# A change to a kernel

A Trainium2 kernel in Tile for eight cores. Each change is traced through the code before it is run; then its result is given, and at the end why.

## The inputs

From the reference program:

~~~python
D_MODEL = 1024
BATCH = 1
SEQ = 512
DEPTH = 1
N_HEADS = 8
HEAD_DIM = 64
N_KV_GROUPS = 2
HEADS_PER_GROUP = N_HEADS // N_KV_GROUPS
ATTN_WIDTH = N_HEADS * HEAD_DIM
KV_WIDTH = N_KV_GROUPS * HEAD_DIM
CMP_BLOCK = 32
CMP_STRIDE = 16
CMP_HIDDEN = 128
SEL_BLOCK = 64
SEL_TOP = 16
WINDOW = 512
Q_CHUNK = 64
FORCE_BONUS = 1.0e4
NEG_INF = -1.0e30
CONV_CH = 512
CONV_WIDTH = 31
FFN_DIM = 2816
FFN_CONV_WIDTH = 3
NORM_EPS = 1e-6
IN_SIZES = (ATTN_WIDTH, KV_WIDTH, KV_WIDTH, KV_WIDTH, KV_WIDTH, KV_WIDTH, KV_WIDTH,
            3 * N_HEADS, 2 * CONV_CH, 2 * D_MODEL)
N_IN = sum(IN_SIZES)
kernel_name = "hybrid_nsa_conformer_convffn"
_drawn_inputs = setup_float32
def setup_float32(seed: int = 0) -> dict:
    key = jax.random.key(0)
    keys = jax.random.split(key, 32)
    counter = [0]
    f32 = jnp.float32
    def nxt():
        k = keys[counter[0]]
        counter[0] += 1
        return k
    def dense(shape, fan_in):
        return jax.random.normal(nxt(), shape, f32) * fan_in ** -0.5
    def gain(shape):
        return 1.0 + 0.05 * jax.random.normal(nxt(), shape, f32)
    def small(shape, scale=0.02):
        return scale * jax.random.normal(nxt(), shape, f32)
    L = DEPTH
    return {
        "x": jax.random.normal(nxt(), (BATCH, SEQ, D_MODEL), f32),
        "norm1_g": gain((L, D_MODEL)),
        "w_in": dense((L, D_MODEL, N_IN), D_MODEL),
        "cmp_pe_k": small((L, CMP_BLOCK, HEAD_DIM), 0.1),
        "cmp_pe_v": small((L, CMP_BLOCK, HEAD_DIM), 0.1),
        "cmp_k_w1": dense((L, CMP_BLOCK * HEAD_DIM, CMP_HIDDEN), CMP_BLOCK * HEAD_DIM),
        "cmp_k_w2": dense((L, CMP_HIDDEN, HEAD_DIM), CMP_HIDDEN),
        "cmp_v_w1": dense((L, CMP_BLOCK * HEAD_DIM, CMP_HIDDEN), CMP_BLOCK * HEAD_DIM),
        "cmp_v_w2": dense((L, CMP_HIDDEN, HEAD_DIM), CMP_HIDDEN),
        "w_attn_br": dense((L, ATTN_WIDTH, D_MODEL), ATTN_WIDTH),
        "conv_dw_w": dense((L, CONV_WIDTH, CONV_CH), CONV_WIDTH),
        "conv_dw_b": small((L, CONV_CH)),
        "conv_ln_g": gain((L, CONV_CH)),
        "conv_ln_b": small((L, CONV_CH)),
        "w_conv_br": dense((L, CONV_CH, D_MODEL), CONV_CH),
        "w_out": dense((L, D_MODEL, D_MODEL), D_MODEL),
        "norm2_g": gain((L, D_MODEL)),
        "ffn_w_up": dense((L, D_MODEL, 2 * FFN_DIM), D_MODEL),
        "ffn_dw_w": dense((L, FFN_CONV_WIDTH, 2 * FFN_DIM), FFN_CONV_WIDTH),
        "ffn_dw_b": small((L, 2 * FFN_DIM)),
        "ffn_w_down": dense((L, FFN_DIM, D_MODEL), FFN_DIM),
        "final_g": gain((D_MODEL,)),
    }
def setup_float32(seed=0):
    import zlib
    import numpy as np
    out = dict(_drawn_inputs(seed))
    spreads = {}
    factors = {'cmp_pe_k': 42.055,
     'cmp_pe_v': 3.037,
     'conv_dw_b': 3.883,
     'conv_ln_g': 2.867,
     'conv_ln_b': 8.0,
     'ffn_dw_b': 4.175,
     'cmp_k_w1': 2.701}
    for name, (base, spread) in spreads.items():
        noise = np.random.default_rng([zlib.crc32(name.encode()), seed]).standard_normal(out[name].shape)
        drawn = base * np.exp(spread * noise) if base else spread * noise
        out[name] = __import__('jax').numpy.asarray(drawn.astype(out[name].dtype))
    for name, factor in factors.items():
        out[name] = (out[name] * factor).astype(out[name].dtype)
    return out
def setup_inputs():
    return {k: jnp.asarray(v).astype(jnp.bfloat16) for k, v in setup_float32(0).items()}
~~~

## The kernel

This version passes the check below.

~~~python
import numpy as np
import concourse.bass as bass
from concourse import mybir
from concourse.libnrt import PhysicalAddress
from concourse.masks import make_identity
from concourse.replica_groups import get_dma_mask_from_physical, logical_to_physical_core_id
BF = mybir.dt.bfloat16
F32 = mybir.dt.float32
ACT = mybir.ActivationFunctionType
ALU = mybir.AluOpType
AX = mybir.AxisListType
GROUPS = [list(range(8))]
EPS = 1e-6
NEG = -1.0e30
def input_shard_spec():
    return {}
def kernel(tc, ins, outs):
    nc = tc.nc
    V, S, P, T = nc.vector, nc.scalar, nc.gpsimd, nc.tensor
    pid = nc.sync.partition_id()
    pidv = nc.vector.partition_id()
    grp = pid // 4
    lq = pid % 4
    x = ins["x"][0]
    w_in = ins["w_in"][0].rearrange("(k p) n -> p k n", p=128)
    out = outs[0][0]
    slope_tab = nc.inline_tensor(np.array([[[2.0 ** -(c + 1)]] * 128 for c in range(8)], np.float32), name="slope_tab")
    SYNC = mybir.DependencyInfo(mybir.DependencyClass.Sync, mybir.DependencyReason.DATA)
    with tc.sbuf_pool(name="c", bufs=1) as cp, tc.sbuf_pool(name="wk", bufs=3) as wk, \
         tc.psum_pool(name="ps", bufs=1) as pp:
        def mm_ps(shape, name, tag="mm", bufs=4):
            return pp.tile(shape, F32, name=name, tag=tag, bufs=bufs)
        def tr_ps(shape, name, dt=BF):
            return pp.tile(shape, dt, name=name, tag="tr", bufs=2)
        def sb(shape, name, dt=BF):
            return cp.tile(shape, dt, name=name)
        def w2k(shape, name, dt=F32):
            return wk.tile(shape, dt, name=name, tag="w2k", bufs=8)
        def ld(out, in_, after=None):
            i = nc.sync.dma_start(out=out, in_=in_)
            if after is not None:
                tc.add_manual_dep(i.ins, after.ins.name, SYNC, reason="keep the DMA queue short")
            return i
        chain = []
        def ldc(out, in_, after=None):
            i = ld(out, in_, after)
            if len(chain) >= 3:
                tc.add_manual_dep(i.ins, chain[-3].ins.name, SYNC, reason="keep the DMA queue short")
            chain.append(i)
            return i
        zT = sb([128, 8, 64], "zT")
        oR = sb([128, 8, 64], "oR")
        gR = [sb([128, 8, 64], f"gR{i}") for i in range(2)]
        hidR = sb([128, 8, 62], "hidR", F32)
        PC = [range(0, 2), range(2, 4), range(4, 8)]
        h2T = [sb([128, len(p), 8, 64], f"h2T{i}") for i, p in enumerate(PC)]
        r2B = sb([128, 8, 64], "r2B", F32)
        dnR = [sb([128, 8, 2, 64], f"dnR{i}") for i in range(4)]
        fin = sb([128, 8, 512], "fin")
        with tc.collective(replica_groups=GROUPS,
                           shared_outs=[zT[0:64], oR[0:64], gR[0][:], gR[1][:], hidR[:], r2B[:]] + [h[:] for h in h2T] + [d[:] for d in dnR] + [fin[:]],
                           sems=17) as cc, tc.manual_schedule():
            sem = list(cc.sems)
            def xchg(dst, src, **kw):
                s = sem.pop(0)
                inc = cc.remote_dma_broadcast_einops(dst, src, remote_sem=s, **kw)
                cc.wait_inc(s, inc, acquire=[dst])
            xr = [wk.tile([128, 1024], BF, name=f"xr{i}", tag="xr", bufs=4) for i in range(4)]
            w_c = sb([128, 8, 2, 64], "w_c")
            w_q = sb([128, 8, 2, 64], "w_q")
            w_v = sb([128, 8, 131], "w_v")
            w_b = sb([128, 8, 2, 64], "w_b")
            w_cv = sb([128, 8, 2, 64], "w_cv")
            w_gm = sb([128, 8, 256], "w_gm")
            g8 = sb([8, 128], "g8")
            slope = sb([128, 1], "slope", F32)
            cw = sb([32, 128], "cw")
            w1 = sb([128, 8, 128], "w1")
            pe8 = sb([8, 128], "pe8")
            w2 = sb([128, 2, 64], "w2")
            vec = sb([24, 128], "vec")
            fw = sb([8, 352], "fw")
            x_own = sb([64, 1024], "x_own")
            w_cb = sb([128, 4, 1024], "w_cb")
            w_at = sb([128, 4, 1024], "w_at")
            w_ot = sb([128, 8, 1024], "w_ot")
            w_up = sb([128, 8, 2, 352], "w_up")
            w_dn = sb([128, 3, 1024], "w_dn")
            ld(xr[0][:], x[0:128, :])
            ld(g8[:], ins["norm1_g"][0].rearrange("(k p) -> k p", p=128))
            ld(xr[1][:], x[128:256, :])
            ld(xr[2][:], x[256:384, :])
            for u in range(2):
                ld(w_c[:, :, u, :], w_in[:, :, bass.ds(grp * 64 + (768 + 256 * u), 64)])
            ld(w_q[:, :, 0, :], w_in[:, :, bass.ds(pid * 64, 64)])
            ld(xr[3][:], x[384:512, :])
            ld(slope[:], slope_tab[bass.ds(pid, 1), :, :].rearrange("o p f -> p (o f)"))
            ld(cw[0:31, 0:64], ins["conv_dw_w"][0][:, bass.ds(pid * 64, 64)])
            ld(cw[31:32, 0:64], ins["conv_dw_b"][0:1, bass.ds(pid * 64, 64)])
            for u in range(2):
                ld(w_v[:, :, 64 * u:64 * u + 64], w_in[:, :, bass.ds(grp * 64 + (896 + 256 * u), 64)])
            ld(w_v[:, :, 128:131], w_in[:, :, bass.ds(pid * 3 + 1280, 3)])
            for u in range(2):
                ld(w_b[:, :, u, :], w_in[:, :, bass.ds(grp * 64 + (512 + 128 * u), 64)])
            for i, nm in enumerate(["k", "v"]):
                ld(pe8[:, 64 * i:64 * i + 64], ins[f"cmp_pe_{nm}"][0][bass.ds(lq * 8, 8), :])
            for u in range(2):
                ld(w_cv[:, :, u, :], w_in[:, :, bass.ds(pid * 64 + (1304 + 512 * u), 64)])
            for i, nm in enumerate(["k", "v"]):
                ld(w1[64 * i:64 * i + 64, :, :], ins[f"cmp_{nm}_w1"][0][bass.ds(lq * 512, 512), :].rearrange("(l d) h -> d l h", d=64))
            w_rows = lambda nm: ins[nm][0].rearrange("(k p) n -> p k n", p=128)
            def ld_rows(t, nm, i, after=None):
                ldc(t[:, i:i + 1, :], w_rows(nm)[:, i:i + 1, :], after)
            def ld_up(i, after=None):
                for av in range(2):
                    ldc(w_up[:, 2 * i:2 * i + 2, av, :], w_rows("ffn_w_up")[:, 2 * i:2 * i + 2, bass.ds(pid * 352 + 2816 * av, 352)], after)
            for i in range(2):
                ldc(w_gm[:, :, 128 * i:128 * i + 128], w_in[:, :, bass.ds(pid * 128 + (2328 + 1024 * (1 - i)), 128)])
            ld(w2[:, 0, :], ins["cmp_k_w2"][0])
            ld(w2[:, 1, :], ins["cmp_v_w2"][0])
            small = [(vec[16:20, :], ins["conv_ln_g"][0].rearrange("(k p) -> k p", p=128)),
                     (vec[20:24, :], ins["conv_ln_b"][0].rearrange("(k p) -> k p", p=128)),
                     (vec[0:8, :], ins["norm2_g"][0].rearrange("(k p) -> k p", p=128)),
                     (vec[8:16, :], ins["final_g"].rearrange("(k p) -> k p", p=128))]
            for av in range(2):
                small.append((fw[4 * av:4 * av + 3, :], ins["ffn_dw_w"][0][:, bass.ds(pid * 352 + 2816 * av, 352)]))
                small.append((fw[4 * av + 3:4 * av + 4, :], ins["ffn_dw_b"][0:1, bass.ds(pid * 352 + 2816 * av, 352)]))
            for i in range(4):
                ld_rows(w_cb, "w_conv_br", i)
                ld(*small[2 * i])
                ld(*small[2 * i + 1])
            ldc(x_own[:], x[bass.ds(pid * 64, 64), :])
            wz = sb([128, 512], "wz")
            V.memset(wz[:], 0.0)
            ident = sb([128, 128], "ident")
            make_identity(nc, ident[:])
            nhalf = sb([128, 4], "nhalf", F32)
            P.memset(nhalf[:], -0.5)
            ones32 = sb([128, 128], "ones32", F32)
            V.memset(ones32[:], 1.0)
            ones = sb([128, 128], "ones")
            V.memset(ones[:], 1.0)
            kcv = sb([128, 544], "kcv")
            V.memset(kcv[:, 512:544], 0.0)
            z2 = sb([128, 544], "z2")
            V.memset(z2[:], 0.0)
            dg = sb([128, 16, 64], "dg")
            V.memset(dg[64:128, 15, :], 0.0)
            dist = w2k([128, 512], "dist")
            P.iota(dist[:], [[1, 512]], base=-384, channel_multiplier=-1, allow_small_or_imprecise_dtypes=True)
            po = pp.tile([64, 512], F32, name="ps_o", tag="acc", bufs=1)
            for w in range(5):
                T.matmul(po[:], lhsT=wz[:, 0:64], rhs=wz[:], start=(w == 0), stop=False)
            ps = tr_ps([128, 8], "ps_g1")
            T.transpose(ps[:], g8[:], ident[0:8, 0:8])
            g1T = sb([128, 8], "g1T", F32)
            V.tensor_copy(g1T[:], ps[:])
            hT = sb([128, 8, 512], "hT")
            ksw = sb([128, 512], "ksw")
            qd = sb([128, 512], "qd")
            vR = sb([128, 4, 128], "vR")
            gt = sb([128, 4, 3], "gt", F32)
            master = sb([128, 512], "master", F32)
            r1 = sb([128, 4], "r1", F32)
            r1h = sb([128, 4], "r1h", F32)
            r1B = sb([128, 512], "r1B", F32)
            psr = pp.tile([128, 512], F32, name="ps_r", tag="u", bufs=1)
            def warm(n):
                for _ in range(n):
                    T.matmul(po[:], lhsT=wz[:, 0:64], rhs=wz[:], start=False, stop=False)
            def xtile(i):
                ps = tr_ps([128, 8, 128], "ps_xt")
                for k in range(8):
                    T.transpose(ps[:, k, :], xr[i][:, 128 * k:128 * k + 128], ident[:])
                V.tensor_tensor(hT[:, :, 128 * i:128 * i + 128], ps[:], g1T[:].unsqueeze(2).broadcast_to([128, 8, 128]), ALU.mult)
            def xscale(i):
                junk = w2k([128, 1024], "junk", BF)
                ss = sb([128, 1], f"ss{i}", F32)
                S.activation(junk[:], xr[i][:], ACT.Square, accum_out=ss[:])
                m = sb([128, 1], f"m1{i}", F32)
                P.tensor_scalar(m[:], ss[:], 1.0 / 1024, EPS, ALU.mult, ALU.add)
                P.tensor_tensor(r1[:, i:i + 1], m[:], nhalf[:, 0:1], ALU.pow)
                d = sb([128, 128], f"d1{i}", F32)
                P.tensor_scalar(d[:], ident[:], r1[:, i:i + 1], None, ALU.mult)
                return d
            def xbcast(i, d):
                T.matmul(psr[:, 128 * i:128 * i + 128], lhsT=ones32[:], rhs=d[:], start=True, stop=True)
            def proj(w, sl, tag="mm", bufs=4, ps=None, ks=range(8)):
                n = sl.stop - sl.start
                if ps is None:
                    ps = mm_ps([128, n], "ps_p", tag, bufs)
                for k in ks:
                    T.matmul(ps[:], lhsT=w(k), rhs=hT[:, k, sl], start=(k == 0), stop=(k == 7))
                return ps
            def pv(h):
                ps = mm_ps([128, 2, 131], "ps_v")
                for kt in range(2):
                    for k in range(8):
                        T.matmul(ps[:, kt, :], lhsT=hT[:, k, 256 * h + 128 * kt:256 * h + 128 * kt + 128], rhs=w_v[:, k, :], start=(k == 0), stop=(k == 7))
                return ps
            def pve(h, ps):
                for kt in range(2):
                    i = 2 * h + kt
                    S.activation(gt[:, i, :], ps[:, kt, 128:131], ACT.Tanh, scale=r1h[:, i:i + 1])
                for kt in range(2):
                    i = 2 * h + kt
                    S.activation(vR[:, i, :], ps[:, kt, 0:128], ACT.Copy, scale=r1[:, i:i + 1])
            lc = lambda k: w_c[:, k, :, :].rearrange("p u c -> p (u c)")
            lqq = lambda k: w_q[:, k, :, :].rearrange("p u c -> p (u c)")
            lb = lambda k: w_b[:, k, :, :].rearrange("p u c -> p (u c)")
            lcv = lambda k: w_cv[:, k, :, :].rearrange("p u c -> p (u c)")
            H = [slice(0, 256), slice(256, 512)]
            FULL = slice(0, 512)
            den = sb([128, 4, 2], "den", F32)
            co = sb([128, 4, 2], "co", F32)
            prs = {}
            def attn_s(i):
                n = 128 * (i + 1)
                pss = []
                for b in range(2):
                    ps = mm_ps([128, 512], "ps_s")
                    T.matmul(ps[:, 0:n], lhsT=qd[64 * b:64 * b + 64, 128 * i:128 * i + 128], rhs=ksw[64 * b:64 * b + 64, 0:n], start=True, stop=True)
                    pss.append(ps)
                return pss
            def attn_x(i, pss, bs=(0, 1)):
                n = 128 * (i + 1)
                for b in bs:
                    sneg = w2k([128, 512], "sneg")
                    nmx = wk.tile([128, 1], F32, name="nmx", bufs=8)
                    V.tensor_tensor_reduce(out=sneg[:, 0:n], in0=pss[b][:, 0:n], in1=master[:, 512 - n:512], scale=-1.0, scalar=3.0e38,
                                           op0=ALU.add, op1=ALU.min, accum_out=nmx[:])
                    pr = wk.tile([128, 512], BF, name="pr", bufs=8)
                    S.activation(pr[:, 0:n], sneg[:, 0:n], ACT.Exp, bias=nmx[:], scale=-1.0, accum_out=den[:, i, b:b + 1])
                    prs[i, b] = pr
            def attn_a(i):
                attn_x(i, attn_s(i))
            def co_a(i, n):
                V.reciprocal(co[:, i:i + n, :], den[:, i:i + n, :])
            def co_b(i, n):
                V.scalar_tensor_tensor(co[:, i:i + n, :], gt[:, i:i + n, 1:3], 1.0, co[:, i:i + n, :], ALU.add, ALU.mult)
            def attn_q(i, b):
                n = 128 * (i + 1)
                pq = wk.tile([128, 512], BF, name="pq", bufs=6)
                V.tensor_scalar(pq[:, 0:n], prs[i, b][:, 0:n], co[:, i, b:b + 1], None, ALU.mult)
                return pq
            def attn_t(i, pqs):
                prT = []
                for b in range(2):
                    pst = tr_ps([128, 4, 128], "ps_pt")
                    for kt in range(i + 1):
                        T.transpose(pst[:, kt, :], pqs[b][:, 128 * kt:128 * kt + 128], ident[:])
                    t = wk.tile([128, 4, 128], BF, name="prT", bufs=8)
                    if b == 0:
                        V.tensor_copy(t[:, 0:i + 1, :], pst[:, 0:i + 1, :])
                    else:
                        S.activation(t[:, 0:i + 1, :], pst[:, 0:i + 1, :], ACT.Copy)
                    prT.append(t)
                return prT
            def attn_c(i, prT):
                for b in range(2):
                    for kt in range(i + 1):
                        T.matmul(po[:, 128 * i:128 * i + 128], lhsT=vR[:, kt, 64 * b:64 * b + 64], rhs=prT[b][:, kt, :], start=False, stop=False)
            xtile(0)
            d0 = xscale(0)
            xtile(1)
            d1 = xscale(1)
            warm(1)
            xtile(2)
            d2 = xscale(2)
            S.activation(w_q[:, :, 1, :], w_q[:, :, 0, :], ACT.Copy)
            V.tensor_scalar(master[:], dist[:], slope[:], None, ALU.mult)
            P.affine_select(master[:], master[:], pattern=[[-1, 512]], base=384, channel_multiplier=1, compare_op=ALU.is_ge, fill=NEG)
            xbcast(0, d0)
            psc0 = proj(lc, H[0])
            xtile(3)
            d3 = xscale(3)
            xbcast(1, d1)
            S.activation(r1B[:, 0:256], psr[:, 0:256], ACT.Copy)
            V.tensor_tensor(ksw[:, H[0]], psc0[:], r1B[:, H[0]], ALU.mult)
            psq0 = proj(lqq, H[0])
            V.scalar_tensor_tensor(qd[:, H[0]], psq0[:], 0.125, r1B[:, H[0]], ALU.mult, ALU.mult)
            P.tensor_scalar(r1h[:], r1[:], 0.5, None, ALU.mult)
            P.tensor_copy(cw[:, 64:128], cw[:, 0:64])
            ps = tr_ps([128, 32], "ps_cw")
            T.transpose(ps[:], cw[:], ident[0:32, 0:32])
            cwT = sb([128, 32], "cwT", F32)
            V.tensor_copy(cwT[:], ps[:])
            psc1 = proj(lc, H[1])
            xbcast(2, d2)
            xbcast(3, d3)
            S.activation(r1B[:, 256:512], psr[:, 256:512], ACT.Copy)
            id2 = sb([128, 64], "id2")
            for hh in range(2):
                P.tensor_scalar(id2[64 * hh:64 * hh + 64, :], ident[64 * hh:64 * hh + 64, 64 * hh:64 * hh + 64], 0.5, None, ALU.mult)
            for hh in range(2):
                n = 16 - hh
                P.tensor_tensor(dg[64 * hh:64 * hh + 64, 0:n, :], id2[64 * hh:64 * hh + 64, :].unsqueeze(1).broadcast_to([64, n, 64]),
                                cwT[64 * hh:64 * hh + 64, hh:31:2].unsqueeze(2).broadcast_to([64, n, 64]), ALU.mult)
            distc = sb([128, 4, 31], "distc", F32)
            P.iota(distc[:], [[-128, 4], [16, 31]], base=31, channel_multiplier=-1, allow_small_or_imprecise_dtypes=True)
            mskc = sb([128, 4, 31], "mskc", F32)
            P.tensor_scalar(mskc[:], distc[:], 0.0, NEG, ALU.is_gt, ALU.mult)
            vrow = sb([128, 4], "vrow", F32)
            P.tensor_scalar(vrow[:], distc[:, :, 0], 0.0, None, ALU.is_le)
            biasc = sb([128, 4, 31], "biasc", F32)
            P.tensor_scalar(biasc[:], distc[:], slope[:], None, ALU.mult)
            P.tensor_tensor(biasc[:], biasc[:], mskc[:], ALU.add)
            attn_a(0)
            V.tensor_tensor(ksw[:, H[1]], psc1[:], r1B[:, H[1]], ALU.mult)
            psq1 = proj(lqq, H[1])
            attn_a(1)
            V.scalar_tensor_tensor(qd[:, H[1]], psq1[:], 0.125, r1B[:, H[1]], ALU.mult, ALU.mult)
            ps = tr_ps([128, 8], "ps_pe")
            T.transpose(ps[:], pe8[:], ident[0:8, 0:8])
            peT = sb([128, 8], "peT", F32)
            S.activation(peT[:], ps[:], ACT.Copy)
            psb = proj(lb, FULL)
            blk0 = sb([128, 8, 31], "blk0", F32)
            blk = sb([128, 8, 31], "blk")
            def own_l(t):
                return t.rearrange("p (n l) -> p l n", l=16)[:, bass.ds((pidv % 2) * 8, 8), bass.ds((pidv % 4) // 2, 31)]
            V.tensor_tensor(blk0[:], own_l(psb[:]), own_l(r1B[:]), ALU.mult)
            V.tensor_tensor(blk[:], blk0[:], peT[:].unsqueeze(2).broadcast_to([128, 8, 31]), ALU.add)
            attn_a(2)
            pscv = proj(lcv, FULL, "u", 1)
            psh = [tr_ps([128, 31], "ps_h", F32) for i in range(2)]
            for l in range(8):
                for i in range(2):
                    T.matmul(psh[i][:], lhsT=w1[64 * i:64 * i + 64, l, :], rhs=blk[64 * i:64 * i + 64, l, :], start=(l == 0), stop=(l == 7))
            hidO = sb([128, 2, 31], "hidO", F32)
            for i in range(2):
                hev = S.activation(hidO[:, i, :], psh[i][:], ACT.Copy)
            xchg(hidR[:], hidO[:].rearrange("p i n -> p (i n)"), repeat="R p n -> S p R n")
            for i in range(4):
                ld_rows(w_at, "w_attn_br", i, hev)
            for i in range(3):
                ld_rows(w_ot, "w_out", i)
            P.memset(fin[:], 0.0)
            ag = w2k([128, 512], "ag")
            V.tensor_tensor(ag[:], pscv[:], r1B[:], ALU.mult)
            thc = w2k([64, 512], "thc")
            S.activation(thc[:], ag[64:128, :], ACT.Tanh, scale=0.5)
            pv0 = pv(0)
            pve(0, pv0)
            pss3 = attn_s(3)
            pv1 = pv(1)
            V.scalar_tensor_tensor(z2[0:64, 30:542], thc[:], 1.0, ag[0:64, :], ALU.add, ALU.mult)
            attn_x(3, pss3, (0,))
            V.tensor_copy(z2[64:128, 29:541], z2[0:64, 30:542])
            co_a(0, 2)
            hid = sb([128, 62], "hid", F32)
            V.tensor_reduce(hid[:], hidR[:, bass.ds((pidv // 4) * 4, 4), :].rearrange("p r n -> p n r"), AX.X, ALU.add)
            co_b(0, 2)
            t1 = sb([128, 62], "t1", F32)
            S.activation(t1[:], hid[:], ACT.Square, scale=0.044715 ** 0.5)
            q0 = [attn_q(0, 0)]
            V.scalar_tensor_tensor(t1[:], t1[:], 1.0, hid[:], ALU.add, ALU.mult)
            S.activation(t1[:], t1[:], ACT.Tanh, scale=0.7978845608028654)
            q0.append(attn_q(0, 1))
            q1 = [attn_q(1, b) for b in range(2)]
            pve(1, pv1)
            ge = sb([128, 2, 31], "ge")
            V.scalar_tensor_tensor(ge[:].rearrange("p i n -> p (i n)"), t1[:], 1.0, hid[:], ALU.add, ALU.mult)
            psd = pp.tile([128, 256], F32, name="ps_dw", tag="u", bufs=1)
            def dwconv(taps):
                for i in taps:
                    for h in range(2):
                        T.matmul(psd[64 * h:64 * h + 64, :], lhsT=dg[:, i, :], rhs=z2[:, 256 * h + 2 * i:256 * h + 2 * i + 256], start=(i == 0), stop=(i == 15))
            dwconv(range(0, 8))
            psv = tr_ps([128, 24], "ps_vec")
            T.transpose(psv[:], vec[:], ident[0:24, 0:24])
            vecT = sb([128, 24], "vecT", F32)
            V.tensor_copy(vecT[:], psv[:])
            prT0 = attn_t(0, q0)
            dwconv(range(8, 12))
            psm = mm_ps([128, 512], "ps_sm")
            pkc, pvc = psm[0:64, 0:31], psm[0:31, 32:96]
            pssc = psm[:, 96:220].rearrange("p (i n) -> p i n", n=31)
            pmu, pvar, prs_ = psm[:, 256:320], psm[0:64, 320:321], psm[:, 384:448]
            T.matmul(pkc, lhsT=w2[:, 0, :], rhs=ge[:, 0, :], start=True, stop=True)
            T.matmul(pvc, lhsT=ge[:, 1, :], rhs=w2[:, 1, :], start=True, stop=True)
            kcT = sb([64, 31], "kcT")
            V.tensor_scalar(kcT[:], pkc, 0.5, None, ALU.mult)
            vc = sb([31, 64], "vc")
            S.activation(vc[:], pvc, ACT.Copy, scale=0.5)
            dwconv(range(12, 16))
            zO = sb([64, 512], "zO")
            for h in range(2):
                S.activation(zO[:, 256 * h:256 * h + 256], psd[64 * h:64 * h + 64, :], ACT.Identity, bias=cwT[64 * h:64 * h + 64, 31:32])
            xchg(zT[0:64], zO[:], rearrange="R p (S f) -> S p R f")
            for i in range(4):
                T.matmul(pssc[:, i, :], lhsT=qd[0:64, 128 * i:128 * i + 128], rhs=kcT[:], start=True, stop=True)
            sc = sb([128, 4, 31], "sc", F32)
            V.tensor_tensor(sc[:], pssc, biasc[:], ALU.add)
            attn_x(3, pss3, (1,))
            mc = sb([128, 4], "mc", F32)
            V.tensor_reduce(mc[:], sc[:], AX.X, ALU.max)
            co_a(2, 1)
            V.tensor_tensor(sc[:], sc[:], mc[:].unsqueeze(2).broadcast_to([128, 4, 31]), ALU.subtract)
            co_b(2, 1)
            pc = sb([128, 4, 31], "pc")
            S.activation(pc[:], sc[:], ACT.Exp)
            prT1 = attn_t(1, q1)
            q2 = [attn_q(2, b) for b in range(2)]
            lg0 = lambda k: w_gm[:, k, 0:128]
            lg1 = lambda k: w_gm[:, k, 128:256]
            psg0 = mm_ps([128, 512], "ps_g0")
            proj(lg0, FULL, ps=psg0, ks=range(0, 7))
            denc = sb([128, 4], "denc", F32)
            V.tensor_reduce(denc[:], pc[:], AX.X, ALU.add)
            zev = V.tensor_copy(zT[64:128, 0:8:2, :], zT[0:64, 1:8:2, :])
            for i in range(3, 8):
                ld_rows(w_ot, "w_out", i, zev)
            ld_up(0)
            zz = zT[:, 0:8:2, :]
            coc = sb([128, 4], "coc", F32)
            V.reciprocal(coc[:], denc[:])
            gtv = sb([128, 4], "gtv", F32)
            V.scalar_tensor_tensor(gtv[:], gt[:, :, 0], 1.0, vrow[:], ALU.add, ALU.mult)
            co_a(3, 1)
            V.tensor_tensor(coc[:], gtv[:], coc[:], ALU.mult)
            co_b(3, 1)
            prT2 = attn_t(2, q2)
            for i in range(4):
                T.matmul(pmu, lhsT=ones[:], rhs=zT[:, 2 * i, :], start=(i == 0), stop=(i == 3))
            pcs = sb([128, 4, 31], "pcs")
            V.tensor_tensor(pcs[:], pc[:], coc[:].unsqueeze(2).broadcast_to([128, 4, 31]), ALU.mult)
            zc = sb([128, 4, 64], "zc", F32)
            V.scalar_tensor_tensor(zc[:], pmu.unsqueeze(1).broadcast_to([128, 4, 64]), -1.0 / 512, zz, ALU.mult, ALU.add)
            zq = sb([128, 4, 64], "zq")
            S.activation(zq[:], zc[:], ACT.Square)
            q3 = [attn_q(3, b) for b in range(2)]
            lnT = sb([128, 8], "lnT", F32)
            V.tensor_scalar(lnT[:], vecT[:, 16:24], 0.5, None, ALU.mult)
            g2T, gfT = vecT[:, 0:8], vecT[:, 8:16]
            attn_c(0, prT0)
            attn_c(1, prT1)
            proj(lg0, FULL, ps=psg0, ks=range(7, 8))
            psct = tr_ps([31, 4, 128], "ps_ct")
            for i in range(4):
                T.transpose(psct[:, i, :], pcs[:, i, :], ident[:])
            for i in range(4):
                T.matmul(pvar, lhsT=zq[:, i, :], rhs=ones[:, 0:1], start=(i == 0), stop=(i == 3))
            psg1 = mm_ps([128, 512], "ps_g1")
            proj(lg1, FULL, ps=psg1, ks=range(0, 3))
            rv = sb([64, 1], "rv", F32)
            V.tensor_scalar(rv[:], pvar, 1.0 / 512, EPS, ALU.mult, ALU.add)
            rvr = sb([64, 1], "rvr", F32)
            P.tensor_tensor(rvr[:], rv[:], nhalf[0:64, 0:1], ALU.pow)
            dln = sb([64, 64], "dln", F32)
            P.tensor_scalar(dln[:], ident[0:64, 0:64], rvr[:], None, ALU.mult)
            pcT = sb([31, 512], "pcT")
            V.tensor_copy(pcT[:], psct[:].rearrange("p i q -> p (i q)"))
            gO = sb([128, 2, 512], "gO")
            gtmp = [w2k([128, 512], f"gtmp{j}") for j in range(2)]
            prT3 = attn_t(3, q3)
            V.tensor_tensor(gtmp[0][:], psg0[:], r1B[:], ALU.mult)
            S.activation(gO[:, 0, :], gtmp[0][:], ACT.Tanh, scale=0.5)
            xchg(gR[0][:], gO[:, 0, :], rearrange="R p (S f) -> S p R f")
            proj(lg1, FULL, ps=psg1, ks=range(3, 4))
            V.tensor_tensor(zc[:], zc[:], lnT[:, 0:4].unsqueeze(2).broadcast_to([128, 4, 64]), ALU.mult)
            attn_c(2, prT2)
            T.matmul(prs_, lhsT=ones32[0:64, :], rhs=dln[:], start=True, stop=True)
            V.tensor_tensor(zc[:], zc[:], prs_.unsqueeze(1).broadcast_to([128, 4, 64]), ALU.mult)
            proj(lg1, FULL, ps=psg1, ks=range(4, 8))
            attn_c(3, prT3)
            T.matmul(po[:], lhsT=vc[:], rhs=pcT[:], start=False, stop=True)
            V.tensor_tensor(zc[:], zc[:], lnT[:, 4:8].unsqueeze(2).broadcast_to([128, 4, 64]), ALU.add)
            tz = sb([128, 4, 64], "tz", F32)
            S.activation(tz[:], zc[:], ACT.Tanh)
            V.tensor_tensor(gtmp[1][:], psg1[:], r1B[:], ALU.mult)
            S.activation(gO[:, 1, :], gtmp[1][:], ACT.Tanh, scale=0.5)
            xchg(gR[1][:], gO[:, 1, :], rearrange="R p (S f) -> S p R f")
            oS = sb([64, 512], "oS")
            oev = S.activation(oS[:], po[:], ACT.Copy, scale=0.5)
            xchg(oR[0:64], oS[:], rearrange="R p (S f) -> S p R f")
            ld_up(1, oev)
            ld_up(2, oev)
            ld_up(3, oev)
            zs = sb([128, 4, 64], "zs")
            V.scalar_tensor_tensor(zs[:], tz[:], 1.0, zc[:], ALU.add, ALU.mult)
            psyc = pp.tile([128, 8, 64], F32, name="ps_yc", tag="u", bufs=1)
            psxt = tr_ps([128, 8, 64], "ps_xt2")
            for k in range(8):
                T.transpose(psxt[:, k, :], x_own[:, 128 * k:128 * k + 128], ident[0:64, 0:64])
            psfw = tr_ps([128, 3, 8], "ps_fw")
            for i in range(3):
                m = 128 if i < 2 else 96
                T.transpose(psfw[0:m, i, :], fw[:, 128 * i:128 * i + m], ident[0:8, 0:8])
            for n in range(8):
                for i in range(4):
                    T.matmul(psyc[:, n, :], lhsT=w_cb[:, i, 128 * n:128 * n + 128], rhs=zs[:, i, :], start=(i == 0), stop=(i == 3))
            V.tensor_copy(oR[64:128, 0:8:2, :], oR[0:64, 1:8:2, :])
            x2T = sb([128, 8, 64], "x2T")
            S.activation(x2T[:], psxt[:], ACT.Copy, scale=2.0)
            fwT = sb([128, 3, 8], "fwT", F32)
            S.activation(fwT[:, 0:2, :], psfw[:, 0:2, :], ACT.Copy)
            S.activation(fwT[0:96, 2, :], psfw[0:96, 2, :], ACT.Copy)
            dummy = sb([1, 4], "dummy", F32)
            S.activation(dummy[:], nhalf[0:1, :], ACT.Silu)
            fdg = sb([128, 2, 3, 96], "fdg")
            for av in range(2):
                P.tensor_tensor(fdg[0:96, av, :, :], ident[0:96, 0:96].unsqueeze(1).broadcast_to([96, 3, 96]),
                                fwT[0:96, 2, 4 * av:4 * av + 3].unsqueeze(2).broadcast_to([96, 3, 96]), ALU.mult)
            psya = [mm_ps([128, 4, 64], f"ps_ya{i}") for i in range(2)]
            mT = sb([128, 8, 64], "mT")
            ma = w2k([128, 8, 64], "ma")
            mb = w2k([128, 8, 64], "mb")
            V.scalar_tensor_tensor(mb[:], gR[0][:], 1.0, psyc[:], ALU.add, ALU.mult)
            psx = [mm_ps([128, 2, 64], "ps_x10"), mm_ps([128, 2, 64], "ps_x11"), pp.tile([128, 4, 64], F32, name="ps_x12", tag="acc", bufs=1)]
            for hf in range(2):
                sl = slice(4 * hf, 4 * hf + 4)
                for n in range(4 * hf, 4 * hf + 4):
                    for i in range(4):
                        T.matmul(psya[hf][:, n % 4, :], lhsT=w_at[:, i, 128 * n:128 * n + 128], rhs=oR[:, 2 * i, :], start=(i == 0), stop=(i == 3))
                if hf == 1:
                    for p, ns in zip(psx, PC):
                        T.matmul(p[:].rearrange("p n f -> p (n f)"), lhsT=ident[:], rhs=x2T[:, ns.start:ns.stop, :].rearrange("p n f -> p (n f)"), start=True, stop=False)
                V.scalar_tensor_tensor(ma[:, sl, :], gR[1][:, sl, :], 1.0, psya[hf][:], ALU.add, ALU.mult)
                V.tensor_tensor(mT[:, sl, :], ma[:, sl, :], mb[:, sl, :], ALU.add)
            x1 = sb([128, 8, 64], "x1", F32)
            x1g = sb([128, 8, 64], "x1g")
            sq2 = sb([128, 8, 64], "sq2")
            def w_out_part(i, ks):
                for n in PC[i]:
                    for k in ks:
                        T.matmul(psx[i][:, n - PC[i].start, :], lhsT=w_ot[:, k, 128 * n:128 * n + 128], rhs=mT[:, k, :], start=False, stop=(k == 7 and n == PC[i].stop - 1))
            for i in range(3):
                w_out_part(i, range(0, 4))
            for i in range(3):
                w_out_part(i, range(4, 8))
                sl = slice(PC[i].start, PC[i].stop)
                V.scalar_tensor_tensor(x1g[:, sl, :], psx[i][:], 0.5, g2T[:, sl].unsqueeze(2).broadcast_to([128, len(PC[i]), 64]), ALU.mult, ALU.mult)
                xchg(h2T[i][:], x1g[:, sl, :], repeat="R p k f -> S p k R f")
                S.activation(sq2[:, sl, :], psx[i][:], ACT.Square, scale=0.5)
            for i in range(3):
                sl = slice(PC[i].start, PC[i].stop)
                V.tensor_scalar(x1[:, sl, :], psx[i][:], 0.5, None, ALU.mult)
            psw = pp.tile([128, 512], F32, name="ps_warm", tag="u", bufs=1)
            def warm2(n):
                for _ in range(n):
                    T.matmul(psw[:], lhsT=wz[:, 0:128], rhs=wz[:], start=True, stop=True)
            tiles = [(i, av) for i in range(3) for av in range(2)]
            pus = [pp.tile([128, 512], F32, name="ps_u", tag="mm", bufs=4) for t in range(4)] + \
                  [pp.tile([128, 512], F32, name="ps_u4", tag="u", bufs=1), pp.tile([128, 512], F32, name="ps_u5", tag="acc", bufs=1)]
            acts = [sb([128, 512], f"act{i}") for i in range(3)]
            us = {}
            pcs_ = {}
            def up(t, pcs=(0, 1, 2)):
                i, av = tiles[t]
                m = 128 if i < 2 else 96
                for pc in pcs:
                    for k in PC[pc]:
                        T.matmul(pus[t][0:m, :], lhsT=w_up[:, k, av, 128 * i:128 * i + m], rhs=h2T[pc][:, k - PC[pc].start, :, :].rearrange("p r f -> p (r f)"),
                                 start=(k == 0), stop=(k == 7))
            pss2 = pp.tile([64, 1], F32, name="ps_ss2", tag="tr", bufs=2)
            warm2(2)
            for k in range(8):
                T.matmul(pss2[:], lhsT=sq2[:, k, :], rhs=ones[:, 0:1], start=(k == 0), stop=(k == 7))
            m2 = sb([64, 1], "m2", F32)
            V.tensor_scalar(m2[:], pss2[:], 1.0 / 1024, EPS, ALU.mult, ALU.add)
            r2 = sb([64, 1], "r2", F32)
            P.tensor_tensor(r2[:], m2[:], nhalf[0:64, 0:1], ALU.pow)
            d2n = sb([64, 64], "d2n", F32)
            V.tensor_scalar(d2n[:], ident[0:64, 0:64], r2[:], None, ALU.mult)
            up(0, (0,))
            up(1, (0,))
            pb2 = pp.tile([128, 64], F32, name="ps_n2b", tag="tr", bufs=2)
            T.matmul(pb2[:], lhsT=ones32[0:64, :], rhs=d2n[:], start=True, stop=True)
            r2O = sb([128, 64], "r2O", F32)
            rev = V.tensor_copy(r2O[:], pb2[:])
            xchg(r2B[:], r2O[:], repeat="R p f -> S p R f")
            r2f = r2B[:].rearrange("p r f -> p (r f)")
            for i in range(3):
                m = 128 if i < 2 else 96
                ldc(w_dn[0:m, i, :], ins["ffn_w_down"][0][bass.ds(pid * 352 + 128 * i, m), :], rev)
            up(0, (1,))
            up(1, (1,))
            def scale(t):
                m = 128 if t < 4 else 96
                u = wk.tile([128, 512], BF, name="u_ffn", bufs=4)
                V.tensor_tensor(u[0:m, :], pus[t][0:m, :], r2f[0:m, :], ALU.mult)
                us[t] = u
            def conv_pe(t):
                pc = tr_ps([128, 512], "ps_c3", F32)
                for j in (2, 1, 0):
                    sh = 2 - j
                    T.matmul(pc[0:96, sh:512], lhsT=fdg[0:96, t - 4, j, :], rhs=us[t][0:96, 0:512 - sh], start=(j == 2), stop=(j == 0))
                pcs_[t] = pc
            def conv_dve(t, parts=(0, 1)):
                i, av = tiles[t]
                fwc = fwT[:, i, 4 * av:4 * av + 4]
                if 0 in parts:
                    y = w2k([128, 512], "y_ffn")
                    S.activation(y[:], us[t][:], ACT.Identity, bias=fwc[:, 3:4], scale=fwc[:, 2:3])
                    V.scalar_tensor_tensor(y[:, 1:], us[t][:, 0:511], fwc[:, 1:2], y[:, 1:], ALU.mult, ALU.add)
                    pcs_[t] = y
                if 1 in parts:
                    y = pcs_[t]
                    V.scalar_tensor_tensor(y[:, 2:], us[t][:, 0:510], fwc[:, 0:1], y[:, 2:], ALU.mult, ALU.add)
            def gate(i):
                m = 128 if i < 2 else 96
                sl = w2k([128, 512], "sl")
                if i < 2:
                    S.activation(sl[:], pcs_[2 * i][:], ACT.Silu)
                else:
                    S.activation(sl[0:m, :], pcs_[4][0:m, :], ACT.Silu, bias=fwT[0:m, 2, 3:4])
                if i < 2:
                    V.tensor_tensor(acts[i][:], sl[:], pcs_[2 * i + 1][:], ALU.mult)
                else:
                    V.scalar_tensor_tensor(acts[i][0:m, :], pcs_[2 * i + 1][0:m, :], fwT[0:m, i, 7:8], sl[0:m, :], ALU.add, ALU.mult)
            up(0, (2,))
            scale(0)
            up(1, (2,))
            scale(1)
            conv_dve(0)
            up(2)
            scale(2)
            conv_dve(1)
            up(3)
            gate(0)
            scale(3)
            conv_dve(2)
            up(4)
            scale(4)
            conv_dve(3, (0,))
            up(5, (0, 1))
            conv_pe(4)
            up(5, (2,))
            scale(5)
            conv_dve(3, (1,))
            gate(1)
            def down(pd, n, i):
                m = 128 if i < 2 else 96
                T.matmul(pd[:], lhsT=w_dn[0:m, i, 128 * n:128 * n + 128], rhs=acts[i][0:m, :], start=(i == 0), stop=(i == 2))
            x2 = sb([128, 8, 64], "x2", F32)
            x2g = sb([128, 8, 64], "x2g")
            sq3 = sb([128, 8, 64], "sq3")
            dnO = [wk.tile([128, 2, 512], BF, name=f"dnO{i}", tag="xr", bufs=4) for i in range(4)]
            pds = [mm_ps([128, 512], "ps_d") for n in range(4)] + [pp.tile([128, 512], F32, name="ps_d4", tag="u", bufs=1)]
            for n in range(4):
                down(pds[n], n, 0)
            conv_pe(5)
            gate(2)
            down(pds[4], 4, 0)
            pds.append(pp.tile([128, 512], F32, name="ps_d5", tag="acc", bufs=1))
            down(pds[5], 5, 0)
            for n in range(6):
                down(pds[n], n, 1)
            for q in range(4):
                for nn in range(2):
                    n = 2 * q + nn
                    if n < 6:
                        pd = pds[n]
                        down(pd, n, 2)
                    else:
                        pd = mm_ps([128, 512], "ps_d")
                        for i in range(3):
                            down(pd, n, i)
                    if nn == 0:
                        S.activation(dnO[q][:, nn, :], pd[:], ACT.Copy)
                    else:
                        V.tensor_copy(dnO[q][:, nn, :], pd[:])
                xchg(dnR[q][:], dnO[q][:], rearrange="R p n (S f) -> S p R n f")
            for q in range(4):
                sl = slice(2 * q, 2 * q + 2)
                pr2 = mm_ps([128, 2, 64], "ps_red")
                for r in range(8):
                    T.matmul(pr2[:].rearrange("p n f -> p (n f)"), lhsT=ident[:], rhs=dnR[q][:, r, :, :].rearrange("p n f -> p (n f)"), start=(r == 0), stop=(r == 7))
                V.tensor_tensor(x2[:, sl, :], pr2[:], x1[:, sl, :], ALU.add)
                S.activation(sq3[:, sl, :], x2[:, sl, :], ACT.Square)
                V.tensor_tensor(x2g[:, sl, :], x2[:, sl, :], gfT[:, sl].unsqueeze(2).broadcast_to([128, 2, 64]), ALU.mult)
            pss3 = mm_ps([128, 1], "ps_ss3")
            for h in range(2):
                for k in range(8):
                    T.matmul(pss3[64 * h:64 * h + 64, :], lhsT=sq3[:, k, :], rhs=ones[:, 0:1], start=(k == 0), stop=(k == 7))
            pf = tr_ps([128, 512], "ps_f")
            for k in range(8):
                T.transpose(pf[64 * (k // 4):64 * (k // 4) + 64, 128 * (k % 4):128 * (k % 4) + 128], x2g[:, k, :], ident[:])
            m3 = sb([128, 1], "m3", F32)
            V.tensor_scalar(m3[:], pss3[:], 1.0 / 1024, EPS, ALU.mult, ALU.add)
            r3 = sb([128, 1], "r3", F32)
            P.tensor_tensor(r3[:], m3[:], nhalf[:, 0:1], ALU.pow)
            fO = sb([128, 512], "fO")
            V.tensor_scalar(fO[:], pf[:], r3[:], None, ALU.mult)
            NP = 4
            W = 128 // NP
            for arm in tc.SwitchCoreId([mybir.EngineType.Pool], n=512):
                rank = arm.logical % 8
                phys = logical_to_physical_core_id(arm.logical - rank, arm.node_id_4)
                root = PhysicalAddress.from_phys(phys, node_id=arm.node_id_4)
                for q in range(NP):
                    cc.remote_dma(fin[W * q:W * q + W, rank, :], fO[W * q:W * q + W, :], remote_sem=sem[q], pid=root.pnc, routing_id=root.rid,
                                  dma_engine_mask=get_dma_mask_from_physical(arm.pa.phys, phys))
                if rank == 0:
                    srcs = [logical_to_physical_core_id(arm.logical + r, arm.node_id_4) for r in range(8)]
                    total = sum(bin(get_dma_mask_from_physical(src, phys)).count("1") for src in srcs)
                    for q in range(NP):
                        cc.wait_inc(sem[q], total, acquire=[fin[W * q:W * q + W]])
            for q in range(NP):
                hf, r0 = (W * q) // 64, (W * q) % 64
                (nc.sync if q % 2 == 0 else nc.scalar).dma_start(
                    out=out[:, 512 * hf:512 * hf + 512].rearrange("(r p) n -> p r n", p=64)[r0:r0 + W], in_=fin[W * q:W * q + W, :, :])
~~~

## The check

Each version is built for the chip and then run in the instruction-level simulator with its race detector on. The run must end, and the outputs must be finite and agree with the reference within bounds. A version can fail by a data race, a semaphore race, a deadlock, NaN or inf, wrong values, a read of memory that it has not written, or a refusal by the build. The simulator fills memory that was never written with NaN and refuses most reads of bytes that still belong to an earlier tile. Tile gives a tile its slot at its first write; tiles of one tag take their slots in the order in which the code first writes them, while other ready work may be reordered; a deadlock over slots is found when the kernel is built. The race detector takes semaphore waits and drains, with what follows from them, as order. Queue order serves between TensorE's matmuls and transposes, except in the row-tile case below; on another engine it does not order a compute instruction's write after an earlier compute instruction's read, whatever the distance. It also counts as data races, when nothing orders them, two engines on one PSUM bank and 32-partition quadrant, reads included; two matmuls from different row tiles of one tiling mode into one bank and quadrant; and two Pool instructions in which different Q7 cores both read or both write the same 16 partitions, the cores being counted from each operand's start partition. A wait on an engine's compute instruction covers its earlier compute instructions. Most reads of SBUF or PSUM bytes last written under another tensor's name are refused, padding included.

## Change 1, to the kernel above

~~~diff
--- before.py
+++ after.py
@@ -493,15 +493,24 @@
             V.tensor_copy(oR[64:128, 0:8:2, :], oR[0:64, 1:8:2, :])
             x2T = sb([128, 8, 64], "x2T")
             S.activation(x2T[:], psxt[:], ACT.Copy, scale=2.0)
-            fwT = sb([128, 3, 8], "fwT", F32)
-            S.activation(fwT[:, 0:2, :], psfw[:, 0:2, :], ACT.Copy)
-            S.activation(fwT[0:96, 2, :], psfw[0:96, 2, :], ACT.Copy)
+            fwT = sb([128, 2, 8], "fwT", F32)
+            S.activation(fwT[:], psfw[:, 0:2, :], ACT.Copy)
+            fwS = sb([128, 2, 4], "fwS", F32)
+            for av in range(2):
+                S.activation(fwS[64 * av:64 * av + 64, 0, :], psfw[0:64, 2, 4 * av:4 * av + 4], ACT.Copy)
+                for h in range(2):
+                    S.activation(fwS[64 * h + 32 * av:64 * h + 32 * av + 32, 1, :], psfw[64:96, 2, 4 * av:4 * av + 4], ACT.Copy)
             dummy = sb([1, 4], "dummy", F32)
             S.activation(dummy[:], nhalf[0:1, :], ACT.Silu)
-            fdg = sb([128, 2, 3, 96], "fdg")
-            for av in range(2):
-                P.tensor_tensor(fdg[0:96, av, :, :], ident[0:96, 0:96].unsqueeze(1).broadcast_to([96, 3, 96]),
-                                fwT[0:96, 2, 4 * av:4 * av + 3].unsqueeze(2).broadcast_to([96, 3, 96]), ALU.mult)
+            fdg = sb([128, 3, 64], "fdg")
+            for h in range(2):
+                P.tensor_tensor(fdg[64 * h:64 * h + 64, :, :], ident[64 * h:64 * h + 64, 64 * h:64 * h + 64].unsqueeze(1).broadcast_to([64, 3, 64]),
+                                fwS[64 * h:64 * h + 64, 1, 0:3].unsqueeze(2).broadcast_to([64, 3, 64]), ALU.mult)
+            w_u4 = sb([128, 8, 2, 64], "w_u4")
+            w_u5 = sb([128, 8, 2, 32], "w_u5")
+            for k in range(0, 8, 2):
+                P.tensor_copy(w_u4[:, k:k + 2, :, :], w_up[:, k:k + 2, :, 256:320])
+                P.tensor_copy(w_u5[:, k:k + 2, :, :], w_up[:, k:k + 2, :, 320:352])
             psya = [mm_ps([128, 4, 64], f"ps_ya{i}") for i in range(2)]
             mT = sb([128, 8, 64], "mT")
             ma = w2k([128, 8, 64], "ma")
@@ -540,19 +549,23 @@
             def warm2(n):
                 for _ in range(n):
                     T.matmul(psw[:], lhsT=wz[:, 0:128], rhs=wz[:], start=True, stop=True)
-            tiles = [(i, av) for i in range(3) for av in range(2)]
+            tiles = [(i, av) for i in range(2) for av in range(2)]
             pus = [pp.tile([128, 512], F32, name="ps_u", tag="mm", bufs=4) for t in range(4)] + \
                   [pp.tile([128, 512], F32, name="ps_u4", tag="u", bufs=1), pp.tile([128, 512], F32, name="ps_u5", tag="acc", bufs=1)]
             acts = [sb([128, 512], f"act{i}") for i in range(3)]
             us = {}
             pcs_ = {}
             def up(t, pcs=(0, 1, 2)):
-                i, av = tiles[t]
-                m = 128 if i < 2 else 96
                 for pc in pcs:
                     for k in PC[pc]:
-                        T.matmul(pus[t][0:m, :], lhsT=w_up[:, k, av, 128 * i:128 * i + m], rhs=h2T[pc][:, k - PC[pc].start, :, :].rearrange("p r f -> p (r f)"),
-                                 start=(k == 0), stop=(k == 7))
+                        lhsT = w_up[:, k, tiles[t][1], 128 * tiles[t][0]:128 * tiles[t][0] + 128] if t < 4 else w_u4[:, k, :, :].rearrange("p a c -> p (a c)")
+                        T.matmul(pus[t][:], lhsT=lhsT, rhs=h2T[pc][:, k - PC[pc].start, :, :].rearrange("p r f -> p (r f)"), start=(k == 0), stop=(k == 7))
+            def up5(ks):
+                for k in ks:
+                    for h in range(2):
+                        pc = 2 if h else k // 2
+                        T.matmul(pus[5][64 * h:64 * h + 64, :], lhsT=w_u5[:, 4 * h + k, :, :].rearrange("p a c -> p (a c)"),
+                                 rhs=h2T[pc][:, 4 * h + k - PC[pc].start, :, :].rearrange("p r f -> p (r f)"), start=(k == 0), stop=(k == 3))
             pss2 = pp.tile([64, 1], F32, name="ps_ss2", tag="tr", bufs=2)
             warm2(2)
             for k in range(8):
@@ -577,59 +590,54 @@
             up(0, (1,))
             up(1, (1,))
             def scale(t):
-                m = 128 if t < 4 else 96
                 u = wk.tile([128, 512], BF, name="u_ffn", bufs=4)
-                V.tensor_tensor(u[0:m, :], pus[t][0:m, :], r2f[0:m, :], ALU.mult)
+                V.tensor_tensor(u[:], pus[t][:], r2f[:], ALU.mult)
                 us[t] = u
-            def conv_pe(t):
-                pc = tr_ps([128, 512], "ps_c3", F32)
+            def conv(t, E):
+                fwc = fwT[:, tiles[t][0], 4 * tiles[t][1]:4 * tiles[t][1] + 4] if t < 4 else fwS[:, 0, :]
+                y = w2k([128, 512], "y_ffn")
+                S.activation(y[:], us[t][:], ACT.Identity, bias=fwc[:, 3:4], scale=fwc[:, 2:3])
+                E.scalar_tensor_tensor(y[:, 1:], us[t][:, 0:511], fwc[:, 1:2], y[:, 1:], ALU.mult, ALU.add)
+                E.scalar_tensor_tensor(y[:, 2:], us[t][:, 0:510], fwc[:, 0:1], y[:, 2:], ALU.mult, ALU.add)
+                pcs_[t] = y
+            def conv5():
+                pc = tr_ps([64, 512], "ps_c3", F32)
                 for j in (2, 1, 0):
                     sh = 2 - j
-                    T.matmul(pc[0:96, sh:512], lhsT=fdg[0:96, t - 4, j, :], rhs=us[t][0:96, 0:512 - sh], start=(j == 2), stop=(j == 0))
-                pcs_[t] = pc
-            def conv_dve(t, parts=(0, 1)):
-                i, av = tiles[t]
-                fwc = fwT[:, i, 4 * av:4 * av + 4]
-                if 0 in parts:
-                    y = w2k([128, 512], "y_ffn")
-                    S.activation(y[:], us[t][:], ACT.Identity, bias=fwc[:, 3:4], scale=fwc[:, 2:3])
-                    V.scalar_tensor_tensor(y[:, 1:], us[t][:, 0:511], fwc[:, 1:2], y[:, 1:], ALU.mult, ALU.add)
-                    pcs_[t] = y
-                if 1 in parts:
-                    y = pcs_[t]
-                    V.scalar_tensor_tensor(y[:, 2:], us[t][:, 0:510], fwc[:, 0:1], y[:, 2:], ALU.mult, ALU.add)
+                    T.matmul(pc[:, sh:512], lhsT=fdg[:, j, :], rhs=us[5][:, 0:512 - sh], start=(j == 2), stop=(j == 0))
+                pcs_[5] = pc
             def gate(i):
-                m = 128 if i < 2 else 96
                 sl = w2k([128, 512], "sl")
-                if i < 2:
-                    S.activation(sl[:], pcs_[2 * i][:], ACT.Silu)
-                else:
-                    S.activation(sl[0:m, :], pcs_[4][0:m, :], ACT.Silu, bias=fwT[0:m, 2, 3:4])
-                if i < 2:
-                    V.tensor_tensor(acts[i][:], sl[:], pcs_[2 * i + 1][:], ALU.mult)
-                else:
-                    V.scalar_tensor_tensor(acts[i][0:m, :], pcs_[2 * i + 1][0:m, :], fwT[0:m, i, 7:8], sl[0:m, :], ALU.add, ALU.mult)
+                S.activation(sl[:], pcs_[2 * i][:], ACT.Silu)
+                V.tensor_tensor(acts[i][:], sl[:], pcs_[2 * i + 1][:], ALU.mult)
+            def gate4():
+                sl = w2k([64, 512], "sl4")
+                S.activation(sl[:], pcs_[4][0:64, :], ACT.Silu)
+                V.tensor_tensor(acts[2][0:64, :], sl[:], pcs_[4][64:128, :], ALU.mult)
+            def gate5():
+                sl = w2k([32, 512], "sl5")
+                S.activation(sl[:], pcs_[5][0:32, :], ACT.Silu, bias=fwS[0:32, 1, 3:4])
+                V.scalar_tensor_tensor(acts[2][64:96, :], pcs_[5][32:64, :], fwS[32:64, 1, 3:4], sl[:], ALU.add, ALU.mult)
             up(0, (2,))
             scale(0)
             up(1, (2,))
             scale(1)
-            conv_dve(0)
+            conv(0, V)
+            conv(1, V)
             up(2)
             scale(2)
-            conv_dve(1)
+            conv(2, V)
             up(3)
             gate(0)
             scale(3)
-            conv_dve(2)
             up(4)
+            conv(3, V)
             scale(4)
-            conv_dve(3, (0,))
-            up(5, (0, 1))
-            conv_pe(4)
-            up(5, (2,))
+            up5(range(0, 4))
+            conv(4, V)
             scale(5)
-            conv_dve(3, (1,))
             gate(1)
+            gate4()
             def down(pd, n, i):
                 m = 128 if i < 2 else 96
                 T.matmul(pd[:], lhsT=w_dn[0:m, i, 128 * n:128 * n + 128], rhs=acts[i][0:m, :], start=(i == 0), stop=(i == 2))
@@ -640,8 +648,8 @@
             pds = [mm_ps([128, 512], "ps_d") for n in range(4)] + [pp.tile([128, 512], F32, name="ps_d4", tag="u", bufs=1)]
             for n in range(4):
                 down(pds[n], n, 0)
-            conv_pe(5)
-            gate(2)
+            conv5()
+            gate5()
             down(pds[4], 4, 0)
             pds.append(pp.tile([128, 512], F32, name="ps_d5", tag="acc", bufs=1))
             down(pds[5], 5, 0)
~~~

### Trace

1. The hunks in order.
- Hunk 1, weights: `fwT` shrinks to `[128, 2, 8]`. `fwS [128, 2, 4]` F32 takes six ScalarE copies out of `psfw[.., 2, ..]`. `fdg` becomes `[128, 3, 64]`, written by two Pool products. `w_u4 [128, 8, 2, 64]` and `w_u5 [128, 8, 2, 32]` are filled by eight Pool copies from `w_up`.
- Hunk 2: `tiles` holds four entries. `up(4)` uses `w_u4` on all 128 rows of `pus[4]`. `up5` writes `pus[5]` in two 64-partition halves.
- Hunk 3: `scale` covers 128 rows. `conv`, `conv5`, `gate`, `gate4` and `gate5` replace the earlier helpers (tags `w2k`, `tr`, buffers `acts[2]`), and the call order changes.
- Hunk 4: `conv5(); gate5()` replace `conv_pe(5); gate(2)`.

2. Who writes what `fwS` reads? `T.transpose(psfw[0:m, i, :], ...)` with i=2 and m=96 fills rows 0..95, which are channels 256..351. The copies read `psfw[0:64, 2, ..]` (channels 256..319) and `psfw[64:96, 2, ..]` (320..351). For av=1, plane 0 is written at rows 64..127. Plane 1 is written at 32h-style starts: 0 and 64 for av=0, 32 and 96 for av=1. All of rows 0..127 in both planes are written, and each column range of 4 is three taps plus the bias. This closes.

3. `fdg` for h=1 reads `ident[64:128, 64:128]` and `fwS[64:128, 1, 0:3]`, both from partition 64, and writes `fdg[64:128]`. Each half is a 64-wide diagonal. `fwT[:]` is `[128, 2, 8]` against `psfw[:, 0:2, :]`, so the shapes agree and the rows were written with m=128.

4. `w_u4[:, k:k+2]` for k=0 reads `w_up[:, 0:2, :, 256:320]`, written by `ld_up(0)`; k=6 reads what `ld_up(3)` writes. Could Pool waiting here close a cycle? The loads of `ld_up(1)` to `ld_up(3)` wait on `oev`, a ScalarE copy already earlier in the order, and all of them on `chain[-3]`, a DMA. Neither needs a later Pool instruction, so no cycle closes. The last 32 columns, 320..351, go to `w_u5`.

5. Space: the kernel holds many buffers, so the total is worth forming, in bytes per partition with 32-byte padding.
- Shared buffers: 32704.
- `w_c` through `w_dn`: 70688.
- `wz` through `r1B`: 21824.
- The remaining `sb` tiles, with the new ones: 35168.
- The `c` pool: 160384.
- The `wk` pool: 8192 (`xr`) + 16384 (`w2k`) + 256 (`nmx`) + 8192 (`pr`) + 6144 (`pq`) + 8192 (`prT`) + 4096 (`u_ffn`) = 51456.
- Sum: 211840.

The Trainium skill's "SBUF — State Buffer" gives about 208 KiB usable, 212992 bytes. The sum fits by about 1,000 bytes, on the listed tiles alone.

6. `up(4)`: `w_u4[:, k, :, :].rearrange("p a c -> p (a c)")` has 128 contiguous columns: 64 of av=0, then 64 of av=1. `pus[4]` rows 0..63 hold the gate side and rows 64..127 the value side. `start` is at k=0 and `stop` at k=7 on one accumulation.

7. `up5(range(0, 4))`: first trip k=0, h=0 reads `w_u5[:, 0]` with `h2T[0][:, 0]`. Then k=0, h=1 reads `w_u5[:, 4]` with `h2T[2][:, 0]`. Middle trip k=2, h=0 gives pc=1, index 2-2=0. Last trip k=3, h=1 gives `w_u5[:, 7]`, `h2T[2][:, 3]`. Does the second `start` clear the first half's bits? The output of h=0 covers quadrants 0 and 1, that of h=1 covers quadrants 2 and 3. The PSUM page limits a clear to the quadrants written, so both groups survive. All operands contract over 128 rows, so the halves differ in column tile only and no row-tile conflict arises.

8. `conv5` contracts `us[5]` over 128 rows with `fdg`. Row c and row 64+c carry the two partial sums of the same channel, both with the same tap, so the product adds them. Output rows 0..31 are gate, 32..63 value. The j=2 trip has sh=0 and covers all 512 columns before the shifted ones. One `[64, 512]` F32 tile is 2048 bytes, one bank. This closes.

9. Slots: `u_ffn` has 4, so `us[4]` takes the slot of `us[0]` after `conv(0, V)`, and `us[5]` that of `us[1]` after `conv(1, V)`. The `w2k` order is y0, y1, y2, sl0, y3, y4, sl1, sl4, sl5. The ninth follows y0, whose last reader is `gate(0)`, already issued. `pds[0..3]` follow `pus[0..3]`, each read by an earlier `scale`. `pds[4]` and `pds[5]` follow `scale(4)` and `scale(5)`. No slot waits on something issued later.

10. `conv(4, V)`: `us[4]`, `y` and `fwS[:, 0, :]` all start at partition 0. The scalars belong to the right rows: rows 64..127 of plane 0 hold the av=1 taps.

11. `gate4`: `V.tensor_tensor(acts[2][0:64, :], sl[:], pcs_[4][64:128, :], ALU.mult)`. Is each input in SBUF? `sl = w2k([64, 512], "sl4")` is SBUF and starts at partition 0. `pcs_[4]` is `y` from `w2k([128, 512], "y_ffn")`, also SBUF, and the slice starts at partition 64. The two SBUF inputs start at 0 and 64. The Trainium skill, "VectorE: DVE Perf Modes", states that the compiler back end compares the start partitions of the SBUF inputs of `tensor_tensor` and refuses the instruction (NCC_IBIR297) when they differ. Tile's added waits address only the hang beside a later instruction, not that refusal. The values would be right: row c of the gate side times row 64+c of the value side. The finding is thus a legality fault, independent of schedule.

12. `gate5`: `V.scalar_tensor_tensor(acts[2][64:96, :], pcs_[5][32:64, :], fwS[32:64, 1, 3:4], sl[:], ...)`. The first tensor lies in PSUM and does not count. The pointer scalar `fwS[32:64]` is SBUF at 32, and `sl` is SBUF at 0. The same comparison includes the pointer scalar of a `scalar_tensor_tensor`, so this line is refused as well. Its one PSUM input is within the limit. Its data are right: `fwS[32:64, 1, 3:4]` is the value-side bias of channels 320..351.

13. `down(.., 2)` reads `acts[2][0:96]`: rows 0..63 from `gate4` (channels 256..319), rows 64..95 from `gate5` (320..351), matching `w_dn[0:96, 2]`. Both writes precede the first `down(pd, n, 2)`.

14. The arithmetic, accumulation groups, slots and ordering hold. Two VectorE instructions take SBUF operands from different start partitions, `gate4` (0 against 64) and `gate5` (32 against 0). Either is met when the kernel is built for the chip, before any value is computed, and `gate4` stands first. The slim space margin would point at the same kind of failure. The forecast is a refusal by the build. The remaining doubt is whether the build applies the back end's comparison, since the values themselves trace correctly.

Verdict before the run: the build refuses it (chance of passing: 23 in 100).

### Result

The version passed the check.

## Why change 1 passed

A near version was refused by the build:

~~~text
ValueError: I-1048: Engine Pool is invalid for TensorScalarPtr instruction. Must be DVE. A scalar_tensor_tensor runs only on the Vector engine (DVE), and the compiler refuses the program. Use nc.vector.scalar_tensor_tensor
~~~

From that version to this one:

~~~diff
--- before.py
+++ after.py
@@ -624,5 +624,5 @@
             scale(1)
             conv(0, V)
-            conv(1, P)
+            conv(1, V)
             up(2)
             scale(2)
@@ -632,5 +632,5 @@
             scale(3)
             up(4)
-            conv(3, P)
+            conv(3, V)
             scale(4)
             up5(range(0, 4))
~~~

The decisive places are the new `conv` and the uneven operands of the two gates. `conv(t, E)` issues both `E.scalar_tensor_tensor` lines. With `conv(1, P)` and `conv(3, P)` the near version was refused: "Engine Pool is invalid for TensorScalarPtr instruction. Must be DVE." Passing `V` at those calls prevents that. The message states this rule.

`gate4` reads `sl[:]` from partition 0 and `pcs_[4][64:128, :]` from 64, both in SBUF. The build accepted it. The Trainium skill's VectorE page says that the compiler back end refuses such a pair (NCC_IBIR297), so page and result disagree. The hang that the page describes is a separate matter, and Tile makes the endangered later Vector instructions wait. A run on a chip: not run.

The regrouped data are right. `w_u4` puts 64 gate and 64 value columns in one stationary operand. `up5` writes `pus[5][0:64]` and `pus[5][64:128]`, different quadrants, so by the PSUM page neither `start` clears the other's bits. Both rows c and 64+c of `fdg` carry the same tap, so `conv5` sums the two partial products. SBUF comes to 211840 of about 212,800 bytes.

The trace in hindsight. The forecast was wrong. Step 11 quoted `V.tensor_tensor(acts[2][0:64, :], sl[:], pcs_[4][64:128, :], ALU.mult)` and took the page's refusal for one the check would make. Step 12 did the same with `fwS[32:64, 1, 3:4]` against `sl[:]`. Both read the start partitions correctly; the refusal is what the run contradicts. Step 14 named this doubt and still forecast a refusal by the build. The printed code has no other Vector instruction with such a pair to show how this build treats it. The only printed sign is the language's promise to add waits for differing quadrants, which presupposes that such instructions can be built; step 11 set it aside. The passing version still has both operand patterns.

Step 14 also said that the slim margin would point at a refusal. The recount gives 211840 bytes again, about 1,000 below the limit, so space closes. Step 2's "32h-style starts" is a slip: the code gives `64 * h + 32 * av`, and its listed starts are right. The remaining closures stand. Step 10 checked `conv(4, V)` without checking engine legality, the rule on which the near version failed.

To carry over. When a helper takes the engine as an argument, check each call against the instructions inside: `scalar_tensor_tensor` runs only on the Vector engine. Here two SBUF inputs of a Vector instruction with different start partitions passed this check, although the skill page describes a back-end refusal.
